# A change to a kernel

A Trainium2 kernel in Tile. Each change is traced through the code before it is run; then its result is given, and at the end why.

## The inputs

From the reference program:

~~~python
D_MODEL = 2048
BATCH = 1
SEQ = 512
DEPTH = 2
GRID_W = 64
CTX_LEN = 256
EPS = 1e-6
ROPE_BASE = 10000.0
CHUNK = 64
Q_BLOCK = 128
RET_HEADS = 4
RET_HD = 128
D_RET = RET_HEADS * RET_HD
GDN_HEADS = 4
GDN_HD = 128
D_GDN = GDN_HEADS * GDN_HD
GDN_CONV = 5
MLA_HEADS = 8
MLA_NOPE = 128
MLA_ROPE = 64
MLA_VD = 128
MLA_Q_RANK = 768
MLA_KV_RANK = 512
D_MLA = MLA_HEADS * MLA_VD
MLA_SCALE = (MLA_NOPE + MLA_ROPE) ** -0.5
D_MIX = D_RET + D_GDN + D_MLA
IN_SPLITS = (D_RET, D_RET, D_RET, D_RET,
             D_GDN, D_GDN, D_GDN, D_GDN, 2 * GDN_HEADS, 2 * GDN_HEADS,
             MLA_Q_RANK, MLA_KV_RANK, MLA_ROPE, D_MLA)
D_IN = sum(IN_SPLITS)
kernel_name = 'hybrid_ret_gdn_mla_prefix_dit'
_drawn_inputs = setup_inputs
def setup_inputs(seed: int = 0) -> dict:
    key = jax.random.key(seed)
    ks = jax.random.split(key, 20)
    f32 = jnp.float32
    def normal(k, shape, scale):
        return jax.random.normal(k, shape, f32) * scale
    def gain(k, shape):
        return 1.0 + 0.02 * jax.random.normal(k, shape, f32)
    base_decay = jnp.log(1.0 - 2.0 ** (-5.0 - jnp.arange(RET_HEADS, dtype=f32)))
    ret_log_decay = base_decay * jnp.exp(0.1 * jax.random.normal(ks[8], (DEPTH, 2, RET_HEADS), f32))
    dt = jnp.exp(jax.random.uniform(ks[10], (DEPTH, 2, GDN_HEADS), f32, math.log(1e-3), math.log(1e-1)))
    gdn_dt_bias = dt + jnp.log(-jnp.expm1(-dt))
    gdn_a_log = jnp.log(jax.random.uniform(ks[11], (DEPTH, 2, GDN_HEADS), f32, 1.0, 16.0))
    return {
        'x': normal(ks[0], (BATCH, SEQ, D_MODEL), 1.0),
        'c': normal(ks[1], (BATCH, D_MODEL), 1.0),
        'ctx': normal(ks[2], (BATCH, CTX_LEN, D_MODEL), 1.0),
        'c_ctx': normal(ks[3], (D_MODEL,), 1.0),
        'ada_w': normal(ks[4], (DEPTH, D_MODEL, 3 * D_MODEL), 0.5 * D_MODEL ** -0.5),
        'ada_b': normal(ks[5], (DEPTH, 3 * D_MODEL), 0.02),
        'norm_w': gain(ks[6], (DEPTH, D_MODEL)),
        'w_in': normal(ks[7], (DEPTH, D_MODEL, D_IN), D_MODEL ** -0.5),
        'ret_log_decay': ret_log_decay,
        'ret_norm_w': gain(ks[9], (DEPTH, RET_HD)),
        'gdn_conv_w': normal(ks[12], (DEPTH, GDN_CONV, 3 * D_GDN), GDN_CONV ** -0.5),
        'gdn_a_log': gdn_a_log,
        'gdn_dt_bias': gdn_dt_bias,
        'gdn_norm_w': gain(ks[13], (DEPTH, GDN_HD)),
        'mla_q_norm_w': gain(ks[14], (DEPTH, MLA_Q_RANK)),
        'mla_w_qb': normal(ks[15], (DEPTH, MLA_Q_RANK, MLA_HEADS * (MLA_NOPE + MLA_ROPE)), MLA_Q_RANK ** -0.5),
        'mla_kv_norm_w': gain(ks[16], (DEPTH, MLA_KV_RANK)),
        'mla_w_kvb': normal(ks[17], (DEPTH, MLA_KV_RANK, MLA_HEADS * (MLA_NOPE + MLA_VD)), MLA_KV_RANK ** -0.5),
        'w_out': normal(ks[18], (DEPTH, D_MIX, D_MODEL), D_MIX ** -0.5),
        'final_norm_w': gain(ks[19], (D_MODEL,)),
    }
def setup_inputs(seed=0):
    import zlib
    import numpy as np
    out = dict(_drawn_inputs(seed))
    spreads = {}
    factors = {'ada_b': 2.975,
     'norm_w': 8.0,
     'ret_norm_w': 8.0,
     'gdn_norm_w': 8.0,
     'mla_q_norm_w': 8.0,
     'mla_w_qb': 4.093,
     'mla_kv_norm_w': 8.0,
     'final_norm_w': 2.916}
    for name, (base, spread) in spreads.items():
        noise = np.random.default_rng([zlib.crc32(name.encode()), seed]).standard_normal(out[name].shape)
        drawn = base * np.exp(spread * noise) if base else spread * noise
        out[name] = __import__('jax').numpy.asarray(drawn.astype(out[name].dtype))
    for name, factor in factors.items():
        out[name] = (out[name] * factor).astype(out[name].dtype)
    return out
~~~

## The kernel

This version passes the check below. Parts that the changes do not touch are left out, as marked.

~~~python
import itertools
import math
from contextlib import ExitStack, contextmanager
import numpy as np
import concourse.bass as bass
import concourse.tile as tile
from concourse import mybir
from concourse._compat import with_exitstack
F32 = mybir.dt.float32
F32R = mybir.dt.float32r
F16 = mybir.dt.float16
AF = mybir.ActivationFunctionType
ALU = mybir.AluOpType
AX = mybir.AxisListType
PSUM = bass.MemoryType.PSUM
DRAM = bass.MemoryType.DRAM
P = 128
DM = 2048
NL = 512
NX = 256
NT = NL + NX
DEPTH = 2
KD = DM // P
EPS = 1e-6
GRID_W = 64
ROPE_BASE = 10000.0
HD = 128
C_RET = 0
C_GDN = 2048
C_AB = 4096
C_CQ = 4112
C_CKV = 4880
C_KR = 5392
C_MG = 5456
NCH = 6
NLEV = 7
PARTS = ((1, 1, 1), (2, 1))
RSCALE = 1024.0
def _rope_tables(dim):
    rows = NL // GRID_W
    row = np.repeat(np.arange(rows), GRID_W).astype(np.float32)
    col = np.tile(np.arange(GRID_W), rows).astype(np.float32)
    q = dim // 4
    inv = (np.float32(ROPE_BASE) ** (-np.arange(q, dtype=np.float32) / np.float32(q))).astype(np.float32)
    cos = np.zeros((dim, NL), np.float32)
    sin = np.zeros((dim, NL), np.float32)
    for half, pos in enumerate((row, col)):
        ang = inv[:, None] * pos[None, :]
        for part in range(2):
            o = half * 2 * q + part * q
            cos[o:o + q] = np.cos(ang)
            sin[o:o + q] = np.sin(ang) * (1.0 if part else -1.0)
    return cos, sin
def _consts():
    i = np.arange(P)
    r, c = i[:, None], i[None, :]
    big = np.float32(1e30)
    blocks = [np.eye(P)]
    cos_r, sin_r = _rope_tables(HD)
    cos_m, sin_m = _rope_tables(64)
    blocks.append((r <= c) * 1.0)
    blocks.append((r >= c) * 1.0)
    blocks.append(np.where(c >= r, 0.0, -big))
    blocks.append(np.where(c <= r, 0.0, -big))
    blocks.append(np.where(c < r, 0.0, big))
    blocks.append(np.where(c > r, 0.0, big))
    sel = np.zeros((P, 2))
    for g in range(4):
        for j in range(2):
            sel[32 * g + j, j] = 1.0
    blocks.append(sel)
    cst = np.concatenate(blocks, axis=1).astype(np.float32)
    lev = []
    for d in range(2):
        for n in range(NLEV):
            b = 1 << n
            same = (r // (2 * b)) == (c // (2 * b))
            hi_r, hi_c = (r % (2 * b)) >= b, (c % (2 * b)) >= b
            lev.append(same & (hi_c & ~hi_r if d == 0 else ~hi_c & hi_r))
    strip = lambda a: np.concatenate([a[32 * i:32 * i + 32, 32 * i:32 * i + 32] for i in range(4)], axis=0)
    lev = [lev[NLEV * d + n] for d in range(2) for n in (5, 6)] + [strip(lev[NLEV * d + n]) for n in range(5) for d in range(2)]
    lev = np.concatenate(lev + [r // 32 == c // 32, strip(np.eye(P))], axis=1).astype(np.float32)
    rope = np.concatenate([cos_r, sin_r], axis=1).astype(np.float32)
    ropem = np.concatenate([np.tile(cos_m, (2, 1)), np.tile(sin_m, (2, 1))], axis=1).astype(np.float32)
    delta = (np.arange(896)[None, :] - 384 - i[:, None]).astype(np.float32)
    return {"cst": cst, "lev": lev, "rope": rope, "ropem": ropem, "delta": delta}
@with_exitstack
def trunk(
    ctx: ExitStack,
    tc: tile.TileContext,
    x, c, ctxt, c_ctx, ada_w, ada_b, norm_w, w_in, ret_log_decay, ret_norm_w,
    gdn_conv_w, gdn_a_log, gdn_dt_bias, gdn_norm_w, mla_q_norm_w, mla_w_qb,
    mla_kv_norm_w, mla_w_kvb, w_out, final_norm_w,
    k_cst, k_lev, k_rope, k_ropem, k_delta,
    out,
):
    nc = tc.nc
    V, S, G, T = nc.vector, nc.scalar, nc.gpsimd, nc.tensor
    dma = nc.sync.dma_start
    const = ctx.enter_context(tc.tile_pool(name="const", bufs=1))
    lp = ctx.enter_context(tc.tile_pool(name="lp", bufs=32))
    wp = ctx.enter_context(tc.tile_pool(name="wp", bufs=2))
    wk = ctx.enter_context(tc.tile_pool(name="wk", bufs=1))
    ps = ctx.enter_context(tc.tile_pool(name="ps", bufs=1, space=PSUM))
    dr = ctx.enter_context(tc.tile_pool(name="dr", bufs=1, space=DRAM))
    def pz(name="z"):
        return ps.tile([P, 512], F32, name=name, tag="z", bufs=3)
    def pm(name="m"):
        return ps.tile([P, 1024], F32, name=name, tag="m", bufs=2)
    def pc(name="ch"):
        return ps.tile([P, 512], F32, name=name, tag="ch", bufs=1)
    def lslot(name, dt=F32R):
        return lp.tile([P, NT], dt, name=name, tag="L")
    BUFS = {"t": 4, "ev": 3, "p": 6, "d": 4, "xr": 1, "lacc": 1}
    def w_(tag, name, dt=F32, n=NT):
        return wk.tile([P, n], dt, name=name, tag=tag, bufs=BUFS[tag])
    mk = lambda name: w_("t", name)
    ev = lambda name: w_("ev", name)
    def abuf(name, n):
        return wk.tile([P, 1024], F32, name=name, tag="a", bufs=1)[:, :n]
    def hbuf(name, n, dt):
        t = wk.tile([P, 2048 // mybir.dt.size(dt)], dt, name=name, tag="h", bufs=5)
        return t[:, :n]
    XTAGS = ["ev"] * 3 + ["a", "xr", "lacc"] + ["d"] * 4 + ["p"] * 6
    def xtile(k):
        return abuf(f"xt{k}", NT) if XTAGS[k] == "a" else w_(XTAGS[k], f"xt{k}")
    S.preload_act_table_set("natural_log_exp_and_others")
    cst = const.tile([P, 7 * P + 2], F32, name="cst")
    dma(out=cst, in_=k_cst)
    blk = lambda j: cst[:, j * P:(j + 1) * P]
    ident = blk(0)
    gmask = (blk(1), blk(2))
    neg_t = (blk(3), blk(4))
    pos_s = (blk(5), blk(6))
    sel = cst[:, 7 * P:7 * P + 2]
    ones = const.tile([P, P], F32, name="ones")
    V.memset(ones, 1.0)
    one1 = const.tile([P, 1], F32, name="one1")
    V.memset(one1, 1.0)
    identk = const.tile([P, P], F32, name="identk")
    V.tensor_scalar(out=identk, in0=ident, scalar1=RSCALE, scalar2=None, op0=ALU.mult)
    ident16 = const.tile([P, P], F16, name="ident16")
    V.tensor_copy(ident16, ident)
    lev16 = const.tile([P, 992], F16, name="lev16")
    levf = lev16[:, :512].rearrange("p (d n c) -> p d n c", d=2, n=2)
    levc = lev16[:, 512:832].rearrange("p (n d c) -> p n d c", n=5, d=2)
    mask32 = lev16[:, 832:960].rearrange("p (a c) -> p a c", c=32)
    identc = lev16[:, 960:992]
    def bc_rows(name, src, n):
        t = const.tile([P, n], F32, name=name)
        G.dma_start(out=t, in_=src.partition_broadcast(P))
        return t
    ld_b = bc_rows("ld_b", ret_log_decay.rearrange("l d h -> (l d h)"), 16)
    al_b = bc_rows("al_b", gdn_a_log.rearrange("l d h -> (l d h)"), 16)
    dt_b = bc_rows("dt_b", gdn_dt_bias.rearrange("l d h -> (l d h)"), 16)
    ngx = const.tile([P, 16], F32, name="ngx")
    par = {}
    rows = lambda ap: ap.rearrange("(n p) -> n p", p=P)
    def col_params(parts, n, name):
        st = mk("pst")
        V.memset(st[:, :P], 0.0)
        o = 0
        for ap in parts:
            r = ap.shape[0] // P
            dma(out=st[o:o + r, :P], in_=rows(ap))
            o += r
        p_ = pz("pst_ps")
        T.transpose(p_[:, :P], st[:, :P], ident)
        d = const.tile([P, n], F32, name=name)
        V.tensor_copy(d, p_[:, :n])
        return d
    def load_params(l):
        par[l, 0] = col_params([ada_b[l], norm_w[l], final_norm_w], 80, f"par{l}0")
        par[l, 1] = col_params([gdn_conv_w[l].rearrange("j c -> (j c)"), mla_q_norm_w[l], mla_kv_norm_w[l],
                                ret_norm_w[l], gdn_norm_w[l]], 72, f"par{l}1")
    @contextmanager
    def prio(v):
        keep, tc.cur_priority = tc.cur_priority, v
        yield
        tc.cur_priority = keep
    def split(hi, lo, src):
        S.copy(hi, src)
        V.tensor_tensor(out=lo, in0=src, in1=hi.bitcast(F32), op=ALU.subtract)
    def load_w(segs, k0, n, m):
        with tc.high_priority():
            return load_w_(segs, k0, n, m)
    def load_w_(segs, k0, n, m):
        out_ = []
        for q0 in range(k0, k0 + n, 4):
            q = min(4, k0 + n - q0)
            raw = wp.tile([P, 4, P], F32, name="raw", tag="raw", bufs=3)
            for ap, c0, ncol in segs:
                dma(out=raw[:, :q, c0:c0 + ncol],
                    in_=ap[q0 * P:(q0 + q) * P].rearrange("(k p) c -> p k c", p=P))
            wh = wp.tile([P, 4, P], F32R, name="wh", tag="wh", bufs=3)
            wl = wp.tile([P, 4, P], F32R, name="wl", tag="wl", bufs=3)
            split(wh[:, :q, :m], wl[:, :q, :m], raw[:, :q, :m])
            out_ += [(wh[:, j, :m], wl[:, j, :m]) for j in range(q)]
        return out_
    def pmm(ws, xs, k0, nk, m, zl, zc, zc_open=True):
        ins = None
        for j, (wh, wl) in enumerate(ws):
            k = k0 + j
            xh, xl = xs[k]
            for w, xx, first, last in ((wh, xh, True, False), (wh, xl, False, False), (wl, xh, False, True)):
                st, sp = first and k == 0, last and k == nk - 1
                T.matmul(zl[:m], lhsT=w, rhs=xx[:, NX:], start=st, stop=sp)
                if zc is not None:
                    i = T.matmul(zc[:m, :NX], lhsT=w, rhs=xx[:, :NX], start=st and zc_open, stop=sp and zc_open)
                    ins = ins or i.ins
        return ins
    def proj(segs, xs, m, need_ctx, ticks=False):
        nk = len(xs)
        zl = pz("zl")
        zc = pz("zc") if need_ctx else None
        if not ticks:
            for k0 in range(0, nk, 8):
                n = min(8, nk - k0)
                pmm(load_w(segs, k0, n, m), xs, k0, nk, m, zl, zc)
            return zl, zc
        ws = load_w(segs, 0, 8, m)
        first = pmm(ws, xs, 0, nk, m, zl, zc)
        job = ada_job(zc, first)
        ws = load_w(segs, 8, 8, m)
        pmm(ws[:6], xs, 8, nk, m, zl, zc)
        if job:
            next(job)
        pmm(ws[6:], xs, 14, nk, m, zl, zc)
        if job:
            next(job)
        return zl, zc
    FIRST = (C_KR, C_GDN, C_GDN + 512, C_GDN + 1024)
    ready = {}
    spare = []
    def in_segs(l, c0):
        if c0 == C_KR:
            return [(w_in[l][:, C_KR:C_KR + 64], 0, 64), (w_in[l][:, C_AB:C_AB + 16], 64, 16)], 80
        return [(w_in[l][:, c0:c0 + P], 0, P)], P
    def first_groups(l, produce, pri=0):
        hs = []
        za, zb, zc2 = pm("f1"), pm("f2"), pz("zc2")
        zs = [(pz("zl"), zc2[:, :NX]), (pz("zl"), zc2[:, NX:] if l < DEPTH - 1 else None),
              (za[:, :512], zb[:, :NX]), (za[:, 512:], zb[:, NX:512])]
        spare.append(zb[:, 512:])
        owner = (1, 2) if l < DEPTH - 1 else (0, 2)
        for qd in range(4):
            hs += produce(qd)
            for i in (1, 0, 2, 3) if qd < 3 else (0, 1, 3, 2):
                segs, m = in_segs(l, FIRST[i])
                with prio(pri + (1000 * qd + 50 * i if pri else 0)):
                    ws = load_w_(segs, 4 * qd, 4, m)
                pmm(ws, hs, 4 * qd, KD, m, *zs[i], i in owner)
        for c0, z in zip(FIRST, zs):
            ready[l, c0] = z
        return hs
    def pair_groups(l, cols, hs, need_ctx):
        zs = [pz("zl") for _ in cols]
        zc = pz("zc2") if need_ctx else None
        zs = [(z, zc[:, i * NX:(i + 1) * NX] if need_ctx else None) for i, z in enumerate(zs)]
        for qd in range(4):
            for i in (0, 1) if qd < 3 else (1, 0):
                segs, m = in_segs(l, cols[i])
                pmm(load_w(segs, 4 * qd, 4, m), hs, 4 * qd, KD, m, *zs[i], i == 0)
        for c0, z in zip(cols, zs):
            ready[l, c0] = z
    def proj_in(l, c0, hs, need_ctx):
        if (l, c0) in ready:
            return ready.pop((l, c0))
        segs, m = in_segs(l, c0)
        return proj(segs, hs, m, need_ctx, True)
    def evac(dst, zl, zc, m=P, scale=1.0):
        S.activation(out=dst[:m, NX:NT], in_=zl[:m], func=AF.Copy, scale=scale)
        if zc is not None:
            S.activation(out=dst[:m, 0:NX], in_=zc[:m, :NX], func=AF.Copy, scale=scale)
    def rsqrt(v, y, t):
        S.activation(out=y, in_=v, func=AF.Ln)
        S.activation(out=y, in_=y, func=AF.Exp, scale=-0.5)
        S.activation(out=t, in_=y, func=AF.Square)
        V.tensor_tensor(out=t, in0=t, in1=v, op=ALU.mult)
        V.tensor_scalar(out=t, in0=t, scalar1=-0.5, scalar2=1.5, op0=ALU.mult, op1=ALU.add)
        V.tensor_tensor(out=v, in0=y, in1=t, op=ALU.mult)
    def colsum(sq, lo):
        m = pm("ss")
        T.matmul(m[:, :NL], lhsT=ones, rhs=sq[:, NX:NT], start=True, stop=True)
        if lo == 0:
            T.matmul(m[:, NL:NT], lhsT=ones, rhs=sq[:, :NX], start=True, stop=True)
        return m
    def rstd_from(m, lo, inv):
        v, y, t = mk("rv"), mk("ry"), mk("rt")
        V.tensor_scalar(out=v[:, NX:NT], in0=m[:, :NL], scalar1=inv, scalar2=EPS, op0=ALU.mult, op1=ALU.add)
        if lo == 0:
            V.tensor_scalar(out=v[:, :NX], in0=m[:, NL:NT], scalar1=inv, scalar2=EPS, op0=ALU.mult, op1=ALU.add)
        rsqrt(v[:, lo:NT], y[:, lo:NT], t[:, lo:NT])
        return v
    def sigmoid(e, src):
        S.activation(out=e, in_=src, func=AF.Abs)
        S.activation(out=e, in_=e, func=AF.Exp, scale=-1.0)
        S.activation(out=e, in_=e, func=AF.Ln, bias=one1[:e.shape[0]])
        V.scalar_tensor_tensor(out=e, in0=src, scalar=0.0, in1=e, op0=ALU.min, op1=ALU.subtract)
        S.activation(out=e, in_=e, func=AF.Exp)
    def silu_mul(dst, src, e):
        sigmoid(e, src)
        V.tensor_tensor(out=dst, in0=src, in1=e, op=ALU.mult)
    gate_d = [[dr.tile([P, NT], F32, name=f"gate_d{l}_{j}") for j in range(16)] for l in range(DEPTH)]
    mix_d = [[dr.tile([P, NT], F32, name=f"mix_d{l}_{j}") for j in range(16)] for l in range(DEPTH)]
    x_d = [[dr.tile([P, NT], F32, name=f"x_d{l}_{j}") for j in range(KD)] for l in range(DEPTH)]
    cq_d = [[dr.tile([P, NT], F32, name=f"cq_d{l}_{j}") for j in range(10)] for l in range(DEPTH)]
    rs_d = [[dr.tile([P, NT], F32, name=f"rs_d{l}_{j}") for j in range(2)] for l in range(DEPTH)]
    ret_d = [[[dr.tile([P, NT], F32, name=f"ret_d{l}_{h}_{w}") for w in range(3)] for h in range(4)] for l in range(DEPTH)]
    kr_d = [dr.tile([64, NT], F32, name=f"kr_d{l}") for l in range(DEPTH)]
    cs32 = const.tile([P, KD, 32], F32, name="cs32")
    ada_t = [const.tile([P, 48, 2], F32, name=f"ada_t{l}") for l in range(DEPTH)]
    s1 = [const.tile([P, KD, 2], F32, name=f"s1_{l}") for l in range(DEPTH)]
    def prep_c():
        cc = col_params([c[0], c_ctx], 32, "cc")
        silu_mul(cc, cc, mk("sile")[:, :32])
        V.memset(cs32, 0.0)
        for j in range(2):
            V.tensor_copy(cs32[:, :, j], cc[:, 16 * j:16 * j + 16])
    def ada_finish(l, n0, n, e, alloc):
        q = alloc("ada_q")
        for j in range(n):
            T.matmul(q[:, 2 * j:2 * j + 2], lhsT=e[j // 2][:, (j % 2) * P:(j % 2 + 1) * P], rhs=sel, start=True, stop=True)
        V.tensor_tensor(out=ada_t[l][:, n0:n0 + n, :],
                        in0=q[:, :2 * n].rearrange("p (a b) -> p a b", b=2),
                        in1=par[l, 0][:, n0:n0 + n].unsqueeze(2).to_broadcast([P, n, 2]), op=ALU.add)
        if 16 <= n0 < 32:
            k0 = n0 - 16
            V.tensor_scalar(out=s1[l][:, k0:k0 + n, :], in0=ada_t[l][:, n0:n0 + n, :],
                            scalar1=1.0, scalar2=None, op0=ALU.add)
            V.tensor_tensor(out=s1[l][:, k0:k0 + n, :], in0=s1[l][:, k0:k0 + n, :],
                            in1=par[l, 0][:, 48 + k0:48 + k0 + n].unsqueeze(2).to_broadcast([P, n, 2]), op=ALU.mult)
    def ada_early(l, s, ring, alloc):
        z = alloc("ada")
        for k in range(KD):
            raw = next(ring)
            ld = dma(out=raw, in_=ada_w[l, k * P:(k + 1) * P, s * 512:(s + 1) * 512])
            g = k % 4
            T.matmul(z[32 * g:32 * g + 32], lhsT=cs32[:, k, :], rhs=raw,
                     start=k < 4, stop=k >= 12, tile_position=(0, 32 * g))
        es = []
        for j in range(2):
            es.append(wp.tile([P, 256], F32, name="ada_e", tag="ada_e", bufs=2))
            S.copy(es[j], z[:, 256 * j:256 * j + 256])
        ada_finish(l, 4 * s, 4, es, alloc)
        return ld
    ada_state = {}
    raw_alloc = [lambda: wp.tile([P, 2, 256], F32, name="araw", tag="raw", bufs=3)]
    def ada_quad(l, s, qd, z, start, own):
        for j in range(2):
            raw = raw_alloc[0]()
            k0 = (4 * qd + 2 * j) * P
            dma(out=raw, in_=ada_w[l, k0:k0 + 2 * P, s * 256:(s + 1) * 256].rearrange("(k p) c -> p k c", p=P))
            for i in range(2):
                g = 2 * j + i
                T.matmul(z[32 * g:32 * g + 32], lhsT=cs32[:, 4 * qd + g, :], rhs=raw[:, i, :],
                         start=start, stop=own and qd % 2 == 1, tile_position=(0, 32 * g))
    ada_jobs = iter([(0, s, q) for s in range(16, 24) for q in (0, 2)] +
                    [(1, s, q) for s in range(24) for q in (0, 2)])
    def ada_run(job, zc, first):
        l, s, qd = job
        z = pz("ada")[:, :256] if zc is None else zc[:, NX:]
        for i in range(2):
            if zc is None:
                ada_quad(l, s, qd + i, z, i == 0, True)
            else:
                with tc.issue_after(first):
                    ada_quad(l, s, qd + i, z, False, False)
            yield
        if qd == 0:
            ada_state[0] = wp.tile([P, 256], F32, name="ada_e", tag="ada_e", bufs=2)
            S.copy(ada_state[0], z)
        else:
            e = ada_state[0]
            V.tensor_tensor(out=e, in0=e, in1=z, op=ALU.add)
            ada_state[1] = (l, 2 * s, 2, [e], pz)
        yield
    def ada_job(zc, first):
        if 1 in ada_state:
            ada_finish(*ada_state.pop(1))
        job = next(ada_jobs, None)
        if job:
            it = ada_run(job, zc, first)
            next(it)
            return it
    def sq_acc(acc, first, src, lo, alloc=mk):
        if first:
            S.activation(out=acc[:, lo:NT], in_=src, func=AF.Square)
        else:
            t = alloc("sq")
            S.activation(out=t[:, lo:NT], in_=src, func=AF.Square)
            V.tensor_tensor(out=acc[:, lo:NT], in0=acc[:, lo:NT], in1=t[:, lo:NT], op=ALU.add)
    def make_h(l, k, xk, rstd):
        t = mk("hx")
        V.tensor_tensor(out=t, in0=xk, in1=rstd, op=ALU.mult)
        for a, b, j in ((NX, NT, 0), (0, NX, 1)):
            S.activation(out=t[:, a:b], in_=t[:, a:b], func=AF.Identity,
                         scale=s1[l][:, k, j:j + 1], bias=ada_t[l][:, k, j:j + 1])
        hh, hl = lslot(f"hh{k}"), lslot(f"hl{k}")
        split(hh, hl, t)
        return hh, hl
    def start():
        prep_c()
        xn = []
        for qd in range(4):
            for i in range(NCH):
                src = ctxt[0, i * P:(i + 1) * P] if i < 2 else x[0, (i - 2) * P:(i - 1) * P]
                n = lp.tile([P, 512], F32, name="xn", tag="L")
                dma(out=n, in_=src[:, qd * 512:(qd + 1) * 512])
                xn.append(n)
        bufs = [lp.tile([P, 512], F32, name=f"ar{i}", tag="L") for i in range(8)]
        bufs += [hbuf(f"ar{8 + i}", 512, F32) for i in range(5)]
        wide = itertools.cycle(bufs + [lp.tile([P, 512], F32, name=f"ar{13 + i}", tag="L") for i in range(8)])
        ring = itertools.cycle(bufs)
        load_params(0)
        ssq = const.tile([P, NCH, 4], F32, name="ssq")
        xt = []
        for k in range(KD):
            m = pm("xtp")
            for i in range(NCH):
                T.transpose(m[:, i * P:(i + 1) * P], xn[6 * (k // 4) + i][:, (k % 4) * P:(k % 4 + 1) * P], ident)
            t = xtile(k)
            (V.tensor_copy if k % 4 else S.copy)(t, m[:, :NT])
            xt.append(t)
            if k % 4 == 3:
                for i in range(NCH):
                    n = xn[6 * (k // 4) + i]
                    S.activation(out=n, in_=n, func=AF.Square, accum_out=ssq[:, i, k // 4:k // 4 + 1])
        v, y, t = (const.tile([P, NCH], F32, name=f"st{i}") for i in range(3))
        V.tensor_reduce(out=v, in_=ssq, op=ALU.add, axis=AX.X)
        V.tensor_scalar(out=v, in0=v, scalar1=1.0 / DM, scalar2=EPS, op0=ALU.mult, op1=ALU.add)
        rsqrt(v, y, t)
        dg, rstd = mk("dg"), mk("rstd")
        for i in range(NCH):
            V.tensor_scalar(out=dg[:, i * P:(i + 1) * P], in0=ident, scalar1=v[:, i:i + 1], scalar2=None, op0=ALU.mult)
        m = pm("rb")
        for a, b in ((0, 512), (512, NT)):
            T.matmul(m[:, a:b], lhsT=ones, rhs=dg[:, a:b], start=True, stop=True)
        V.tensor_copy(rstd, m[:, :NT])
        def produce(qd):
            with prio(base + 1000 * qd):
                src = wide if qd < 2 else ring
                ada_early(0, qd, src, pc)
                ld[0] = ada_early(0, 4 + qd, src, lambda name: spare[0])
            return [make_h(0, k, xt[k], rstd) for k in range(4 * qd, 4 * qd + 4)]
        ld = [None]
        base = tc.cur_priority
        tc.cur_priority = base + 8000
        hs = first_groups(0, produce, base + 700)
        with tc.issue_after(ld[0].ins):
            for k in (0, 1, 2, 10, 11, 12, 13, 14, 15, 6, 7, 8, 9, 3, 4, 5):
                dma(out=x_d[0][k], in_=xt[k])
        for o, w in ((0, 512), (512, 480)):
            lv = mk("lv")
            dma(out=lv[:, :w], in_=k_lev[:, o:o + w])
            V.tensor_copy(lev16[:, o:o + w], lv[:, :w])
        S.activation(out=ngx, in_=al_b, func=AF.Exp)
        V.tensor_scalar(out=ngx, in0=ngx, scalar1=-1.0, scalar2=None, op0=ALU.mult)
        load_params(1)
        return hs
    def phase_a(l, hs):
        last = l == DEPTH - 1
        parB = par[l, 1]
        if True:
            pt = lambda name, dt=F32: w_("p", name, dt)
            dt_ = lambda name, dt=F32: w_("d", name, dt)
            xr_ = lambda name, dt: w_("xr", name, dt)
            h16 = lambda name: hbuf(name, NT, F16)
            sm = lambda name, shape: wk.tile(shape, F32, name=name, tag=name, bufs=1)
            c6 = lambda ap: ap[:, :NT].rearrange("p (n c) -> p n c", c=P)
            c4 = lambda ap: ap[:, :NT].rearrange("p (n a c) -> p n a c", a=4, c=32)
            def gate(c0, j):
                lo_ctx = not last
                zl, zc = proj_in(l, (c0), hs, lo_ctx)
                z, e = ev("gz"), ev("ge")
                lo = 0 if lo_ctx else NX
                evac(z, zl, zc)
                silu_mul(z[:, lo:], z[:, lo:], e[:, lo:])
                dma(out=gate_d[l][j][:, lo:], in_=z[:, lo:])
            accs = {}
            def latent(c0, j, need_ctx):
                kind = 0 if j < 6 else 1
                zl, zc = proj_in(l, (c0), hs, need_ctx)
                e = ev("ce")
                lo = 0 if need_ctx else NX
                evac(e, zl, zc)
                if kind not in accs:
                    accs[kind] = w_("lacc", "lacc")
                    sq_acc(accs[kind], True, e[:, lo:], lo)
                else:
                    sq_acc(accs[kind], False, e[:, lo:], lo, ev)
                dma(out=cq_d[l][j][:, lo:], in_=e[:, lo:])
                if j == 5 or j == 9:
                    n = 768 if kind == 0 else 512
                    r = rstd_from(colsum(accs[kind], lo), lo, 1.0 / n)
                    dma(out=rs_d[l][kind][:, lo:], in_=r[:, lo:NT])
            tiny = lambda name: wk.tile([P, NCH], F32, name=name, tag=name, bufs=2)
            def token_rstd(src, c0, sq, fill_v):
                ss, y, t = tiny("nss"), tiny("nry"), tiny("nrt")
                for n in range(c0, NCH):
                    S.activation(out=sq[:, n * P:(n + 1) * P], in_=src[:, n * P:(n + 1) * P], func=AF.Square,
                                 accum_out=ss[:, n:n + 1])
                fill_v(ss[:, c0:])
                rsqrt(ss[:, c0:], y[:, c0:], t[:, c0:])
                return ss
            def turn(dst, src, c0):
                for n in range(c0, NCH):
                    T.transpose(dst[:, n * P:(n + 1) * P], src[:, n * P:(n + 1) * P], ident)
            def scale_tokens(dst, src, r, c0):
                V.tensor_tensor(out=c6(dst)[:, c0:], in0=c6(src)[:, c0:],
                                in1=r[:, c0:].unsqueeze(2).to_broadcast([P, NCH - c0, P]), op=ALU.mult)
            def mean_eps(ss):
                V.tensor_scalar(out=ss, in0=ss, scalar1=1.0 / HD, scalar2=EPS, op0=ALU.mult, op1=ALU.add)
            def out_norm(o, lo, wcol, j, fill_v=mean_eps):
                c0 = lo // P
                g = mk("og")
                dma(out=g[:, lo:NT], in_=gate_d[l][j][:, lo:])
                sq = mk("osq")
                r = token_rstd(o, c0, sq, fill_v)
                scale_tokens(sq, o, r, c0)
                m = pm("ot")
                turn(m, sq, c0)
                V.scalar_tensor_tensor(out=g[:, lo:NT], in0=m[:, lo:NT], scalar=wcol, in1=g[:, lo:NT],
                                       op0=ALU.mult, op1=ALU.mult)
                dma(out=mix_d[l][j][:, lo:], in_=g[:, lo:NT])
            def kr_ab():
                zl, zc = proj_in(l, C_KR, hs, True)
                e = ev("kre")
                evac(e, zl, zc, 80)
                dma(out=kr_d[l], in_=e[0:64])
                m = pm("abp")
                for n in range(NCH):
                    T.transpose(m[:, 16 * n:16 * n + 16], e[64:80, n * P:(n + 1) * P], ident[64:80, 64:80])
                ab = sm("ab", [P, NCH, 16])
                V.tensor_copy(ab, m[:, :96].rearrange("p (n c) -> p n c", c=16))
                a, b = ab[:, :, 0:8], ab[:, :, 8:16]
                sh = [P, NCH, 8]
                bcst = lambda t: t[:, 8 * l:8 * l + 8].unsqueeze(1).to_broadcast(sh)
                V.tensor_tensor(out=a, in0=a, in1=bcst(dt_b), op=ALU.add)
                u, w, g, be = sm("sp_u", sh), sm("sp_w", sh), sm("gg", sh), sm("beta", sh)
                V.tensor_scalar(out=u, in0=a, scalar1=-1.0, scalar2=None, op0=ALU.mult)
                V.tensor_tensor(out=u, in0=u, in1=a, op=ALU.min)
                S.activation(out=u, in_=u, func=AF.Exp)
                V.tensor_scalar(out=w, in0=u, scalar1=1.0, scalar2=None, op0=ALU.add)
                S.activation(out=g, in_=w, func=AF.Ln)
                V.tensor_scalar(out=be, in0=w, scalar1=-1.0, scalar2=None, op0=ALU.add)
                V.tensor_tensor(out=u, in0=u, in1=be, op=ALU.subtract)
                V.reciprocal(w, w)
                V.tensor_tensor(out=u, in0=u, in1=w, op=ALU.mult)
                V.tensor_tensor(out=g, in0=g, in1=u, op=ALU.add)
                V.tensor_scalar(out=a, in0=a, scalar1=0.0, scalar2=None, op0=ALU.max)
                V.tensor_tensor(out=g, in0=g, in1=a, op=ALU.add)
                V.tensor_tensor(out=g, in0=g, in1=bcst(ngx), op=ALU.mult)
                S.activation(out=be, in_=b, func=AF.Exp, scale=-1.0)
                V.tensor_scalar(out=be, in0=be, scalar1=1.0, scalar2=None, op0=ALU.add)
                V.reciprocal(be, be)
                gcol, glast = sm("gcol", sh), sm("glast", sh)
                m2 = pm("gcp")
                for d in range(2):
                    T.matmul(m2[:, 48 * d:48 * d + 48], lhsT=gmask[d], rhs=g.rearrange("p n c -> p (n c)"),
                             start=True, stop=True)
                T.matmul(m2[:, 512:560], lhsT=ones, rhs=g.rearrange("p n c -> p (n c)"), start=True, stop=True)
                for d in range(2):
                    V.tensor_copy(gcol[:, :, 4 * d:4 * d + 4],
                                  m2[:, 48 * d:48 * d + 48].rearrange("p (n c) -> p n c", c=8)[:, :, 4 * d:4 * d + 4])
                V.tensor_copy(glast, m2[:, 512:560].rearrange("p (n c) -> p n c", c=8))
                egl, ekd, nbe = sm("egl", sh), sm("ekd", sh), sm("nbe", sh)
                S.activation(out=egl, in_=glast, func=AF.Exp)
                V.tensor_tensor(out=ekd, in0=glast, in1=gcol, op=ALU.subtract)
                S.activation(out=ekd, in_=ekd, func=AF.Exp)
                S.activation(out=nbe, in_=gcol, func=AF.Exp)
                V.tensor_scalar(out=nbe, in0=nbe, scalar1=-1.0, scalar2=None, op0=ALU.mult)
                return g, be, gcol, egl, ekd, nbe
            def conv_in(dst, c0, grp, need_ctx):
                zl, zc = proj_in(l, c0, hs, need_ctx)
                z = ev("cz")
                lo = 0 if need_ctx else NX
                evac(z, zl, zc)
                y = mk("cy")
                w = lambda j: parB[:, 12 * j + grp:12 * j + grp + 1]
                S.activation(out=y[:, lo:NT], in_=z[:, lo:NT], func=AF.Copy, scale=w(2))
                for j in (0, 1, 3, 4):
                    o = j - 2
# ... lines 584 to 591 left out
            def gdn_head(h, gs):
# ... lines 593 to 650 left out
                A = [abuf("A0", NT), pt("A1")]
                A16 = w_("xr", "A16", F16, 2 * NT)
                A16 = [A16[:, :NT], A16[:, NT:]]
                m = pm("kkp")
# ... lines 655 to 670 left out
                for d in both:
                    V.tensor_tensor(out=c4(Ab[d]), in0=c4(A16[d]), in1=mask32.unsqueeze(1).to_broadcast([P, NCH, 4, 32]), op=ALU.mult)
                cc = h16("vt")
                Xc, vc = cc[:, :384], cc[:, 384:]
                e4 = lambda ap: ap.rearrange("p (d n c) -> p d n c", d=2, c=32)
                spread = lambda dst, src: V.tensor_tensor(
# ... lines 677 to 697 left out
                for n_ in range(2):
# ... lines 699 to 708 left out
                    for d in both:
                        mx = ps.tile([P, 2048], F16, name="xtp16", tag="m", bufs=2)
# ... lines 711 to 716 left out
                for _ in range(2):
                    R = [None] * 2
                    for d in both:
# ... lines 720 to 722 left out
                        R[d] = h16("R")
                        V.scalar_tensor_tensor(out=c6(R[d]), in0=c6(m), scalar=-RSCALE, in1=bc(identk),
                                               op0=ALU.mult, op1=ALU.add)
                        m = pm("xrp")
# ... lines 727 to 735 left out
                small = lambda name, tag, bufs: wk.tile([P, P], F32, name=name, tag=tag, bufs=bufs)
# ... lines 737 to 777 left out
            def ret_raw(h, which):
                need = which > 0 or not last
                lo = 0 if need else NX
                zl, zc = proj_in(l, C_RET + 512 * which + h * P, hs, need)
                z = ev("rw")
                evac(z, zl, zc, scale=HD ** -0.5 if which == 1 else 1.0)
                dma(out=ret_d[l][h][which][:, lo:], in_=z[:, lo:])
            def ret_head(h):
# ... lines 786 to 831 left out
                for i in range(NCH):
                    sl = slice(i * P, (i + 1) * P)
                    cc = i < 2 and not last
                    w = NT if cc else NL
                    s_ = pm("rs_")
                    for a, b, st, sp in ((kh, qh, True, False), (kh, ql, False, False), (kl, qh, False, True)):
                        T.matmul(s_[:, :NL], lhsT=a[:, sl], rhs=b[:, NX:], start=st, stop=sp)
                        if cc:
                            T.matmul(s_[:, NL:NT], lhsT=a[:, sl], rhs=b[:, :NX], start=st, stop=sp)
                    p_ = mk("rp")
                    if i < 2:
                        V.tensor_tensor(out=p_[:, :NL], in0=s_[:, :NL], in1=tb2[:, P - P * i:P - P * i + NL], op=ALU.mult)
                    else:
                        o = 384 - P * (i - 2)
                        V.tensor_tensor(out=p_[:, :NL], in0=s_[:, :NL], in1=tb[:, o:o + NL], op=ALU.mult)
                    if cc:
                        o = 384 - P * i
                        V.tensor_tensor(out=p_[:, NL:NT], in0=s_[:, NL:NT], in1=tb[:, o:o + NX], op=ALU.mult)
                    ph, pl = dt_("ph", F32R), dt_("pl", F32R)
                    split(ph[:, :w], pl[:, :w], p_[:, :w])
                    for a, b, st, sp in ((vh, ph, True, False), (vh, pl, False, False), (vl, ph, False, True)):
                        T.matmul(acc[:, :NL], lhsT=a[:, sl], rhs=b[:, :NL], start=st and i == 0, stop=sp and i == NCH - 1)
                        if cc:
                            T.matmul(acc[:, NL:NT], lhsT=a[:, sl], rhs=b[:, NL:NT], start=st and i == 0, stop=sp and i == 1)
                o = mk("ro")
                S.copy(o[:, NX:], acc[:, :NL])
# ... lines 858 to 876 left out
    def phase_b(l):
# ... lines 878 to 880 left out
        SC = (128 + 64) ** -0.5
        if True:
            sm = lambda name, shape: wk.tile(shape, F32, name=name, tag=name, bufs=4)
# ... lines 884 to 901 left out
            def rope_apply(z):
                r = mk("rt")
                for b in range(8):
                    dma(out=r[16 * b:16 * b + 16, :NL], in_=z[16 * (b ^ 1):16 * (b ^ 1) + 16, NX:])
                V.tensor_tensor(out=r[:, :NL], in0=r[:, :NL], in1=rope[:, NL:], op=ALU.mult)
                V.tensor_tensor(out=z[:, NX:], in0=z[:, NX:], in1=rope[:, :NL], op=ALU.mult)
                V.tensor_tensor(out=z[:, NX:], in0=z[:, NX:], in1=r[:, :NL], op=ALU.add)
# ... lines 909 to 917 left out
            def up_rope(h):
# ... lines 919 to 927 left out
                for e in range(2):
                    own, other = slice(64 * e, 64 * e + 64), slice(64 - 64 * e, 128 - 64 * e)
                    st = w_("d", "qr", F32R)
                    S.copy(st[own, qlo:], z[own, qlo:])
                    V.tensor_tensor(out=st[other, qlo:], in0=zs[other, qlo:], in1=hs_[other, qlo:].bitcast(F32), op=ALU.subtract)
                    qrope[h + e] = st
            def up_part(h, part):
                seg, xs, need = ((wq[:, h * 192:h * 192 + P], cq, not last), (wkv[:, h * 256:h * 256 + P], ckv, True),
# ... lines 936 to 949 left out
            def scores(h, qs, width, m, off):
                (qh, ql), (kh, kl) = heads[h][:2]
                segs = [(off, 0, 256)] if width == 256 else [(0, NX, 512), (512, 0, 256)]
                ops = ((qh, kh), (qh, kl), (ql, kh), (qrope[h], krh), (qrope[h], krl))
                for i, (a, b) in enumerate(ops):
                    for po, ko, n in segs:
                        T.matmul(m[:, po:po + n], lhsT=a[:, qs], rhs=b[:, ko:ko + n], start=i == 0, stop=i == len(ops) - 1)
            def softmax(src, dst):
                mx, sm_, rc = sm("mx", [P, 1]), sm("sm_", [P, 1]), sm("rc", [P, 1])
                V.tensor_reduce(out=mx, in_=src, op=ALU.max, axis=AX.X)
                V.tensor_scalar(out=mx, in0=mx, scalar1=-SC, scalar2=None, op0=ALU.mult)
                S.activation(out=dst, in_=src, func=AF.Exp, bias=mx, scale=SC, accum_out=sm_)
                V.reciprocal(rc, sm_)
                V.tensor_scalar(out=dst, in0=dst, scalar1=rc, scalar2=None, op0=ALU.mult)
            probs, outs = {}, {}
            def first_half(h, u):
                if u == 0:
                    g, res, acc = ev("g"), ev("res"), pc("oacc")
                    dma(out=g[:, qlo:], in_=gate_d[l][8 + h][:, qlo:])
                    outs[h] = (g, res, acc)
# ... lines 970 to 1033 left out
    def phase_c(l, res):
# ... lines 1035 to 1049 left out
        for k in range(KD):
# ... lines 1051 to 1062 left out
            if last:
# ... lines 1064 to 1067 left out
                for i in range(4):
                    if k % 6 == 0:
                        nat[i, k // 6] = w_(("p", "p", "d")[k // 6] if i < 3 or k // 6 == 2 else ("ev", "ev")[k // 6],
                                            f"nat{i}_{k // 6}")
                    o = nat[i, k // 6][:, (k % 6) * P:(k % 6 + 1) * P]
# ... lines 1073 to 1079 left out
        v, y, t = (wk.tile([P, 4], F32, name=n, tag=n, bufs=1) for n in ("fv", "fy", "ft"))
# ... lines 1081 to 1095 left out
_INS = ['x', 'c', 'ctx', 'c_ctx', 'ada_w', 'ada_b', 'norm_w', 'w_in', 'ret_log_decay', 'ret_norm_w',
        'gdn_conv_w', 'gdn_a_log', 'gdn_dt_bias', 'gdn_norm_w', 'mla_q_norm_w', 'mla_w_qb',
        'mla_kv_norm_w', 'mla_w_kvb', 'w_out', 'final_norm_w']
_OUTS = [((1, 512, 2048), 'float32')]
def kernel(**inputs):
# ... lines 1101 to 1108 left out
    for name, a in feed.items():
        arrays[f"in_{name}_dram"] = a
        args.append(nc.dram_tensor(f"in_{name}_dram", a.shape, _mybir.dt.from_np(a.dtype), kind="ExternalInput").ap())
    for i, (shape, dtype) in enumerate(_OUTS):
        dt = _mybir.dt.from_np(np.dtype(dtype))
        args.append(nc.dram_tensor(f"out_{i}_dram", shape, dt, kind="ExternalOutput").ap())
# ... lines 1115 to 1120 left out
~~~

## The check

Each version is built for the chip and then run in the instruction-level simulator with its race detector on. The run must end, and the outputs must be finite and agree with the reference within bounds. A version can fail by a data race, a semaphore race, a deadlock, NaN or inf, wrong values, a read of memory that it has not written, or a refusal by the build. The simulator fills memory that was never written with NaN and refuses most reads of bytes that still belong to an earlier tile. Tile gives a tile its slot at its first write; tiles of one tag take their slots in the order in which the code first writes them, while other ready work may be reordered; a deadlock over slots is found when the kernel is built. The race detector takes semaphore waits and drains, with what follows from them, as order. Queue order serves between TensorE's matmuls and transposes, except in the row-tile case below; on another engine it does not order a compute instruction's write after an earlier compute instruction's read, whatever the distance. It also counts as data races, when nothing orders them, two engines on one PSUM bank and 32-partition quadrant, reads included; two matmuls from different row tiles of one tiling mode into one bank and quadrant; and two Pool instructions in which different Q7 cores both read or both write the same 16 partitions, the cores being counted from each operand's start partition. A wait on an engine's compute instruction covers its earlier compute instructions. Most reads of SBUF or PSUM bytes last written under another tensor's name are refused, padding included.

## Change 1, to the kernel above

~~~diff
--- before.py
+++ after.py
@@ -137,7 +137,7 @@
     V.memset(ones, 1.0)
     one1 = const.tile([P, 1], F32, name="one1")
     V.memset(one1, 1.0)
-    identk = const.tile([P, P], F32, name="identk")
+    identk = const.tile([P, P], F16, name="identk")
     V.tensor_scalar(out=identk, in0=ident, scalar1=RSCALE, scalar2=None, op0=ALU.mult)
     ident16 = const.tile([P, P], F16, name="ident16")
     V.tensor_copy(ident16, ident)
@@ -156,7 +156,7 @@
     ngx = const.tile([P, 16], F32, name="ngx")
     par = {}
     rows = lambda ap: ap.rearrange("(n p) -> n p", p=P)
-    def col_params(parts, n, name):
+    def col_params(parts, n, name, alloc=None):
         st = mk("pst")
         V.memset(st[:, :P], 0.0)
         o = 0
@@ -166,7 +166,7 @@
             o += r
         p_ = pz("pst_ps")
         T.transpose(p_[:, :P], st[:, :P], ident)
-        d = const.tile([P, n], F32, name=name)
+        d = alloc(name)[:, :n] if alloc else const.tile([P, n], F32, name=name)
         V.tensor_copy(d, p_[:, :n])
         return d
     def load_params(l):
@@ -188,7 +188,7 @@
         out_ = []
         for q0 in range(k0, k0 + n, 4):
             q = min(4, k0 + n - q0)
-            raw = wp.tile([P, 4, P], F32, name="raw", tag="raw", bufs=3)
+            raw = wp.tile([P, 4, P], F32, name="raw", tag="raw", bufs=4)
             for ap, c0, ncol in segs:
                 dma(out=raw[:, :q, c0:c0 + ncol],
                     in_=ap[q0 * P:(q0 + q) * P].rearrange("(k p) c -> p k c", p=P))
@@ -312,7 +312,7 @@
     ada_t = [const.tile([P, 48, 2], F32, name=f"ada_t{l}") for l in range(DEPTH)]
     s1 = [const.tile([P, KD, 2], F32, name=f"s1_{l}") for l in range(DEPTH)]
     def prep_c():
-        cc = col_params([c[0], c_ctx], 32, "cc")
+        cc = col_params([c[0], c_ctx], 32, "cc", mk)
         silu_mul(cc, cc, mk("sile")[:, :32])
         V.memset(cs32, 0.0)
         for j in range(2):
@@ -345,7 +345,7 @@
         ada_finish(l, 4 * s, 4, es, alloc)
         return ld
     ada_state = {}
-    raw_alloc = [lambda: wp.tile([P, 2, 256], F32, name="araw", tag="raw", bufs=3)]
+    raw_alloc = [lambda: wp.tile([P, 2, 256], F32, name="araw", tag="raw", bufs=4)]
     def ada_quad(l, s, qd, z, start, own):
         for j in range(2):
             raw = raw_alloc[0]()
@@ -413,7 +413,8 @@
         wide = itertools.cycle(bufs + [lp.tile([P, 512], F32, name=f"ar{13 + i}", tag="L") for i in range(8)])
         ring = itertools.cycle(bufs)
         load_params(0)
-        ssq = const.tile([P, NCH, 4], F32, name="ssq")
+        stat = ev("stat")
+        ssq = stat[:, :24].rearrange("p (a b) -> p a b", b=4)
         xt = []
         for k in range(KD):
             m = pm("xtp")
@@ -426,7 +427,7 @@
                 for i in range(NCH):
                     n = xn[6 * (k // 4) + i]
                     S.activation(out=n, in_=n, func=AF.Square, accum_out=ssq[:, i, k // 4:k // 4 + 1])
-        v, y, t = (const.tile([P, NCH], F32, name=f"st{i}") for i in range(3))
+        v, y, t = (stat[:, 24 + 6 * i:30 + 6 * i] for i in range(3))
         V.tensor_reduce(out=v, in_=ssq, op=ALU.add, axis=AX.X)
         V.tensor_scalar(out=v, in0=v, scalar1=1.0 / DM, scalar2=EPS, op0=ALU.mult, op1=ALU.add)
         rsqrt(v, y, t)
~~~

### Trace

1. The hunks, in order.
- `identk` goes from F32 to F16, shape [128,128], pool `const`, 512 to 256 bytes per partition.
- `col_params` gains the argument `alloc`; `d` comes from `alloc(name)[:, :n]` when it is given.
- Tag "raw" in `wp`, tile `raw` [128,4,128] F32: bufs 3 to 4.
- `prep_c` passes `mk`, so `cc` moves from `const` to tag "t" (4 slots, [128,768] F32).
- Tag "raw", tile `araw` [128,2,256] F32: bufs 3 to 4.
- `ssq` becomes columns 0:24 of a new tile `stat` of tag "ev" (3 slots).
- `v, y, t` become columns 24:30, 30:36, 36:42 of `stat`.

2. `identk`. Written by `V.tensor_scalar(out=identk, in0=ident, scalar1=RSCALE, ...)`. Does F16 hold the values? They are 0 and 1024.0 = 2^10, both exact, and below 65504. The printed reader is `V.scalar_tensor_tensor(out=c6(R[d]), in0=c6(m), scalar=-RSCALE, in1=bc(identk), ...)`: `m` is in PSUM, `identk` is the one SBUF input, and VectorE computes in fp32 internally. The definition of `bc` and any other reader in `gdn_head` are left out. The printed use keeps its values.

3. `cc` in tag "t". Order of first writes in `prep_c`: `pst` by `V.memset(st[:, :P], 0.0)`, `cc` by `V.tensor_copy(d, p_[:, :n])`, `sile` by `S.activation(out=e, in_=src, func=AF.Abs)`. That is 3 of 4 slots. Columns 0:32 of `cc` are written, and the reads `cc[:, 0:16]` and `cc[:, 16:32]` stay inside them. Does `cc` hold a slot that a later tile needs before its release? The next "t" tiles are the two `pst` of `load_params(0)`: the first takes slot four, the second needs `pst` of `prep_c` released, which happens after its `T.transpose`. `cc` is released after the second `V.tensor_copy(cs32[:, :, j], ...)`, which depends on nothing later in the tag. No printed line reads `cc` afterwards; the ada matmuls read `cs32`. The "t" ring turns freely.

4. Tag "raw". Both sizes are 2048 bytes per partition (4·128·4 and 2·256·4), and both printed allocations now say `bufs=4`. A further slot removes a wait and adds none. Space: growth 2048 bytes; savings 256 (`identk`), 128 (`cc`), 96 (`ssq`), and 3 × 24 or 3 × 32 with padding (`st0..2`), so about 550 to 580; net growth about 1470 to 1500 bytes. The printed pools, in bytes: `lp` 32 × 3072 = 98304; `wk` tags t, ev, p, d, xr, lacc 19 × 3072 = 58368, "a" 4096, "h" 5 × 2048 = 10240; `wp` raw 8192, wh and wl 12288, ada_e 2048; together 193536. `const`: cst 3592, ones 512, identk 256, ident16 256, lev16 1984, four 64-byte tiles 256, par 1216, cs32 2048, ada_t 768, s1 256, one1 4, about 11150. Small `wk` tiles printed: ab 384, nine [P,6,8] tiles 1728, a few hundred more. The sum is near 207000. The Trainium skill, "SBUF — State Buffer", gives about 208 KiB (212992 bytes) usable per partition on trn2. The `small` tiles of `gdn_head` and any tiles of the left-out phases cannot be counted, so the total cannot be formed. A refusal for space is possible and not shown.

5. `stat`, its slices and writers. `ssq[:, i, k // 4]` is column 4i + k//4: for k = 3 columns 0, 4, …, 20; for k = 15 columns 3, 7, …, 23. All 24 are written by `accum_out` before `V.tensor_reduce(out=v, in_=ssq, ...)`. `v`, `y`, `t` are disjoint and end at 42 < 768; `rsqrt` writes `y` and `t` before it reads them. The addressing is sound.

6. `stat`, its slot. `BUFS` gives "ev" 3 slots, and `XTAGS = ["ev"] * 3 + [...]` puts `xt0`, `xt1`, `xt2` in that tag. The call `ev("stat")` stands before the loop, but the slot is given at the first write. Running the loop:
- k = 0: `S.copy(t, m[:, :NT])` writes `xt0`, ev slot 1.
- k = 1: `V.tensor_copy` writes `xt1`, ev slot 2.
- k = 2: `V.tensor_copy` writes `xt2`, ev slot 3.
- k = 3: `xt3` goes to tag "a"; then `k % 4 == 3` holds and `S.activation(out=n, in_=n, func=AF.Square, accum_out=ssq[:, i, 0:1])` is the first write of `stat`. It is the fourth tile of the tag, so it needs one of the three released.
- k = 7, 11, 15: the same tile again, behind that first write.

7. When is `xt0` released? After all its readers. One is `V.tensor_tensor(out=t, in0=xk, in1=rstd, op=ALU.mult)` in `make_h(0, k, xt[k], rstd)` of `produce(0)`, for k = 0..3, so it covers `xt1` and `xt2` alike. The other is `dma(out=x_d[0][k], in_=xt[k])`, issued after the last ada load. What does `rstd` need? `V.tensor_copy(rstd, m[:, :NT])` reads the matmuls with `rhs=dg[:, a:b]`; `dg` is written with `scalar1=v[:, i:i + 1]`; `v` is `stat[:, 24:30]`, reduced from `ssq` = `stat[:, :24]`. The chain: `stat` waits for a free ev slot; each ev slot waits for `make_h` to read its `xt` tile; `make_h` waits for `rstd`; `rstd` waits for `stat`. This is a closed cycle through all three slots.

8. Does another write order open it? If `stat` took a slot first, `xt2` would be the fourth tile. `stat` needs the squares at k = 15 before its release. The square at k = 3 overwrites `xn[i]` in place after the transposes for k = 0..3; those go to `pm("xtp")` with 2 slots, so the transposes for k = 4 onward need `m` of k = 2 evacuated into `xt2` within two trips. `xt2` would wait for `stat`, `xt0` or `xt1`; `stat` is released only after `dg`, which needs the k = 15 squares, which follow the k = 15 transposes, which need "m" slots behind the copy into `xt2`. Four tiles are live at once on three slots in either order. In the version before the change these statistics sat in `const`, and the tag held exactly three.

9. Neighbours and waits. No instruction is added or removed; only operands move. The squares on ScalarE and the reduce on VectorE now share one SBUF tile, with dependencies that Tile draws itself, and no PSUM bank changes hands.

10. Weighing. The slot cycle on tag "ev" in steps 6 to 8 is certain on every schedule and rests on printed lines only: the first write of `stat` at k = 3 finds `xt0`, `xt1`, `xt2` in all three slots, and their release needs `rstd`. It would be found when the kernel is built. The lack of SBUF space from the fourth "raw" slot is possible, could be met first at the build, but does not follow from the countable bytes, which leave about 6000 for the unseen tiles. The dtype of `identk` and the move of `cc` show no fault. The forecast is a deadlock over slots, reported by the build.

Verdict before the run: it deadlocks (chance of passing: 3 in 100).

### Result

The version deadlocked.

~~~text
DeadlockException: Deadlock detected!
Tile stat_349 (needed by I-386, InstActivation from kernel.py::429) is waiting for a slot of tag 'ev' of pool 'wk' (bufs=3); all of that tag's slots are held by xt0_357, xt1_366, xt2_375.
Tile ar13_321 (needed by I-570, InstDMACopy from kernel.py::337) is waiting for a slot of tag 'L' of pool 'lp' (bufs=32); all of that tag's slots are held by ar0_308, ar1_309, ar2_310, ar3_311, ar4_312, ar5_313, ar6_314, ar7_315, xn_260, xn_262, xn_264, xn_266, xn_268, xn_270, xn_272, xn_274, xn_276, xn_278, xn_280, xn_282, xn_284, xn_286, xn_288, xn_290, xn_292, xn_294, xn_296, xn_298, xn_300, xn_302, xn_304, xn_306.
Tile wh_754 (needed by I-756, InstTensorCopy from kernel.py::182) is waiting for a slot of tag 'wh' (without tag= or offset=, a tile's tag is its name) of pool 'wp' (bufs=3); all of that tag's slots are held by wh_663, wh_694, wh_724.
Tile raw_991 (needed by I-992, InstDMACopy from kernel.py::193) is waiting for a slot of tag 'raw' (without tag= or offset=, a tile's tag is its name) of pool 'wp' (bufs=4); all of that tag's slots are held by raw_752, raw_900, raw_930, raw_961.
If the tiles on a line above must be live at the same time, raise bufs= for their tag or give some of them another tag.
  line 1116, in kernel: with _tile.TileContext(nc) as tc:
~~~

## Trying a fix

Steps 6 and 7 found this fault. The first line of the message is their cycle: `stat_349` at I-386, line 429, waits on tag 'ev', bufs=3, held by `xt0_357`, `xt1_366`, `xt2_375`. The lines on 'L', 'wh' and 'raw' name work stalled behind it.

~~~diff
--- before.py
+++ after.py
@@ -414,5 +414,5 @@
         ring = itertools.cycle(bufs)
         load_params(0)
-        stat = ev("stat")
+        stat = mk("stat")
         ssq = stat[:, :24].rearrange("p (a b) -> p a b", b=4)
         xt = []
~~~

No `xt` tile uses tag "t", whose four slots serve `cc`, `sile` and the `pst` tiles first, all released without `rstd`. Then `stat`, `dg` and `rstd` fit together, and `stat` is free once `dg` is written. The statistics stay outside `const`, and no byte is added. What remains is the space total with four "raw" slots, a hidden reader of the F16 `identk`, and left-out lines; these are the smaller risks. Chance of passing: 85 in 100.

The patched version passed the check.

The run confirms the cure: `stat` in tag "t" closes no new cycle, and the build with four "raw" slots succeeds, so the space doubt is settled. The F16 `identk` and the moved `cc` also pass. The patched version was not run on a chip. The patch adds no order beyond the need and gives up no part of the change. A small `const` tile would also take `stat` out of tag "ev", but it adds bytes, and whether it fits was not run.

## Why change 1 failed

The rule that decides the case is that tiles live together need as many slots as there are of them. It comes from the message; the count of four on three slots comes from the code. Before the change `ssq`, `v`, `y` and `t` sat in `const`, so tag "ev" held exactly three tiles in this phase and the squares that feed `rstd` waited for no slot that `rstd` must free.

On a chip. The build stops while the instructions are being ordered, so no program exists and nothing reaches a chip.

The trace in hindsight. Steps 6 and 7 decided it, naming the waiting tile, its writer and the three holders.

Step 8 is false at "the transposes for k = 4 onward need `m` of k = 2 evacuated into `xt2`". Tag "m" has 2 slots; with one held, the other can serve k = 3 to 15 in turn, so "in either order" is not established (not run). The fixed order of first writes makes that case moot.

The sums of step 4 recount correctly: 193536 and 11148. Steps 2 and 4 rested partly on left-out lines and said so. The patched version answers the space doubt: it keeps the fourth "raw" slot and puts `stat` in an existing slot of tag "t", so its total is that of the failing version, and it builds. It also keeps the F16 `identk` and the moved `cc`.

To carry over. When a tile moves from a pool of its own into a shared tag, list the tiles of that tag that are live at its first write and count them against `bufs`. If the slots are full, follow each holder's last reader back to see whether it depends on the new tile. Do the same for each tile of the tag that is first written while the new tile is live.
